# A change to a kernel

A Trainium2 kernel in raw Bass. Each change is traced through the code before it is run; then its result is given, and at the end why.

## The inputs

From the reference program:

~~~python
D_MODEL = 1024
BATCH = 1
SEQ = 256
DEPTH = 2
GRID_W = 64
CTX_LEN = 256
D_FF = 2816
CONV_WIDTH = 31
CONV_PAD = (CONV_WIDTH - 1) // 2
N_Q_HEADS = 16
N_KV_HEADS = 4
HEAD_DIM = 64
WINDOW = 128
BLOCK = 128
ROPE_BASE = 10000.0
NORM_EPS = 1e-6
N_MOD = 9
N_CONV_LAYERS = (DEPTH + 1) // 2
N_ATTN_LAYERS = DEPTH // 2
Q_DIM = N_Q_HEADS * HEAD_DIM
KV_DIM = N_KV_HEADS * HEAD_DIM
N_HEADS = D_MODEL // HEAD_DIM
MOBA_HEADS = N_HEADS // 2
DIL_HEADS = N_HEADS - MOBA_HEADS
MOBA_BLOCK = 256
MOBA_TOPK = 3
MOBA_QCHUNK = 16
DIL_PAIRS = ((128, 1), (512, 4), (2048, 16))
DIL_BLOCK = 128
NSA_HEADS = N_HEADS
NSA_GROUPS = 4
NSA_HPG = NSA_HEADS // NSA_GROUPS
NSA_CMP_LEN = 32
NSA_CMP_STRIDE = 16
NSA_CMP_HIDDEN = 2 * HEAD_DIM
NSA_SEL_BLOCK = 64
NSA_SEL_TOPN = 16
NSA_WINDOW = 512
NSA_WIN_BLOCK = 128
NSA_QCHUNK = 32
NSA_FORCE = 1.0e6
REL_BUCKETS = 32
REL_MAX_DIST = 2048
FFN_HIDDEN = -((-8 * D_MODEL) // (3 * 256)) * 256
PLE_DIM = 256
N_EVEN = (DEPTH + 1) // 2
def setup_inputs(seed=0):
    out = dict(first_inputs(seed))
    for name, value in second_inputs(seed + 1).items():
        if name != "x":
            out[name + "_2"] = value
    return out
def setup_inputs(seed=0):
    import zlib
    import numpy as np
    out = dict(_drawn_inputs(seed))
    spreads = {}
    factors = {'conv_pw1_b': 8.0,
     'conv_dw_b': 5.316,
     'conv_ln_b': 7.179,
     'conv_pw2_b': 4.038,
     'attn_sink': 8.0,
     'norm_mix_2': 8.0,
     'norm_ffn_2': 5.176,
     'norm_ple_2': 200.0,
     'qn_moba_2': 8.0,
     'kn_moba_2': 8.0,
     'qn_dil_2': 8.0,
     'kn_dil_2': 8.0,
     'qn_nsa_2': 8.0,
     'kn_cmp_2': 100.314,
     'kn_slc_2': 8.0,
     'kn_win_2': 8.0,
     'cmp_k_pos_2': 8.0,
     'cmp_k_b1_2': 64.0,
     'cmp_k_b2_2': 187.564,
     'cmp_v_pos_2': 24.371,
     'cmp_v_b1_2': 200.0,
     'cmp_v_b2_2': 64.0}
    for name, (base, spread) in spreads.items():
        noise = np.random.default_rng([zlib.crc32(name.encode()), seed]).standard_normal(out[name].shape)
        drawn = base * np.exp(spread * noise) if base else spread * noise
        out[name] = jnp.asarray(drawn.astype(out[name].dtype))
    for name, factor in factors.items():
        out[name] = (out[name] * factor).astype(out[name].dtype)
    return out
~~~

## The kernel

This version passes the check below. Parts that the changes do not touch are left out, as marked.

~~~python
from contextlib import ExitStack
import numpy as np
import concourse.bass as bass
from concourse import mybir
F32 = mybir.dt.float32
F32R = mybir.dt.float32r
ALU = mybir.AluOpType
ACT = mybir.ActivationFunctionType
AX = mybir.AxisListType
P = 128
D = 1024
DT = D // P
S = 256
HID = 2816
HT = HID // P
NH, HD, NKV = 16, 64, 4
SLAB_K, SLAB_N = 8, 256
SLAB = SLAB_K * SLAB_N
FIRST, SECOND = slice(0, SLAB // 2), slice(SLAB // 2, SLAB)
# ... lines 20 to 59 left out
def small_constants():
    i = np.arange(P)
    ident = np.eye(P)
# ... lines 63 to 71 left out
    pick = np.zeros((P, 4))
# ... lines 73 to 86 left out
VCOL = {}
_at = 0
for _name, _n in VECTORS:
    VCOL[_name] = _at
    _at += _n
NVEC = _at
NCONST = 4 * P + 2 * NCMP + 4
class Stage:
    def __init__(self, kind, slabs=0, T=S, mod=None, layer=0, ada=0, gate=None, how=None, gain=None, what=None):
        self.kind, self.slabs, self.T, self.mod, self.layer = kind, slabs, T, mod, layer
        self.ada, self.gate, self.how, self.gain, self.what = ada, gate, how, gain, what
        self.late, self.feeds, self.norm = False, None, None
def ffn_stages(layer, tokens, ada=0, mod=None):
    return [Stage("up", 22 + ada, T=tokens, ada=ada), Stage("down", 12, T=tokens, mod=mod)]
def make_plan():
    st = [Stage("start"), Stage("ada", 10)]
    both = 2 * S
    for layer in range(2):
# ... lines 105 to 113 left out
        if layer == 0:
            st += [Stage("pw1", 8, T=both), Stage("conv"), Stage("pw2", 4, T=both, mod=1),
# ... lines 116 to 118 left out
                   Stage("down", 12, T=both, mod=2)]
        else:
            st += [Stage("qkv", 6), Stage("att", what="window"), Stage("wo", 4, T=S, mod=1),
                   Stage("norm", T=S, how="mod", mod=2)]
            st += ffn_stages(1, S, mod=2)
    st += [Stage("norm", T=S, how="final")]
# ... lines 125 to 131 stand in the diff
        st += [Stage("wo", 4, T=S, mod=None),
               Stage("norm", T=S, how="gain", gain=VCOL["norm_ffn"] + DT * layer)]
        st += ffn_stages(layer, S)
        st.insert(-1, Stage("pleload", layer=layer))
        st += [Stage("pleproj", 1, layer=layer), Stage("norm", T=S, how="gain", gain=VCOL["norm_ple"] + DT * layer),
               Stage("plegate", 4, layer=layer)]
# ... lines 138 to 144 left out
def plan_with_counts():
    at = dict(up=0, rs=0, add=0, n=0, m=0, u=0, h=0, sq=0, sum=0, std=0, g=0, q=0, att=0, qk=0, gp=0, ple=0)
    plan = make_plan()
    made, before = 0, None
    for st in plan:
        st.made = made
        st.add0, st.up0, st.rs0 = at["add"], at["up"], at["rs"]
        st.n0, st.m0, st.g0, st.q0, st.qk0, st.att0 = at["n"], at["m"], at["g"], at["q"], at["qk"], at["att"]
        st.gp0, st.ple0 = at["gp"], at["ple"]
# ... lines 154 to 160 stand in the diff
            at["q"] += st.ada
        elif st.kind == "ada":
            at["q"] += st.slabs
        elif st.kind == "norm":
            st.items = 2 * DT if (st.how == "mod" and st.T == 2 * S) else DT
            st.shared = st.how == "gain" and not st.late
# ... lines 167 to 184 left out
        if st.kind in ("down", "pw2", "wo", "ada"):
            at["sq"] += 4
            at["add"] += 4
        if st.kind in ("norm", "conv"):
# ... lines 189 to 192 left out
        if st.kind not in ("mods", "pleload", "pleproj"):
# ... lines 194 to 200 left out
def freed(m):
    return 2 + m // 2
# ... lines 203 to 218 left out
def across(ap, n, at=1):
# ... lines 220 to 222 left out
def build(nc, slabs_d, x_d, vec_d, const_d, w2_d, tab_d, hot_d, rope_d, mask_d, p_d, out_d, stop_after=None):
# ... lines 224 to 226 left out
        end.kind = "end"
# ... lines 228 to 232 left out
    with ExitStack() as ctx:
        def sb(name, shape, dt=F32, where=ctx):
            return where.enter_context(nc.sbuf_tensor(name, shape, dt))
        def sem(name):
            return ctx.enter_context(nc.semaphore(name))
        x = sb("x", [P, DT, 2 * S])
        hhi = sb("hhi", [P, DT, 2 * S], F32R)
        hlo = sb("hlo", [P, DT, 2 * S], F32R)
        raw = sb("raw", [P, 2, SLAB])
        whi = sb("whi", [P, 2, SLAB], F32R)
        wlo = sb("wlo", [P, 2, SLAB], F32R)
# ... lines 244 to 249 left out
        mA = sb("mA", [P, 3, DT, 2])
        mB = sb("mB", [P, 3, DT, 2])
# ... lines 252 to 258 stand in the diff
        junk = sb("junk", [P, 1])
        junk_act = sb("junk_act", [P, 1])
# ... lines 261 to 278 left out
        with ExitStack() as at:
# ... lines 280 to 283 left out
            vt = sb("vt", [P, 2048], F32, at)
            sc = sb("sc", [P, 4, 512], F32, at)
            pT = sb("pT", [P, 2, 512], F32, at)
# ... lines 287 to 309 left out
        ident = const[:, 0:P]
# ... lines 311 to 313 left out
        pick = const[0:36, NCONST - 4:NCONST]
# ... lines 315 to 318 left out
        acc = ctx.enter_context(nc.psum_tensor("acc", [P, 2, 2, 512], F32))
        Mod = ctx.enter_context(nc.psum_tensor("Mod", [P, 512], F32))
        B = [Mod] + [ctx.enter_context(nc.psum_tensor(f"bank{i}", [P, 512], F32)) for i in (5, 6, 7)]
# ... lines 322 to 324 left out
        hi_half = sem("hi_half")
        hi_ready = sem("hi_ready")
        lo_half = sem("lo_half")
        lo_ready = sem("lo_ready")
        half_used = sem("half_used")
        slab_used = sem("slab_used")
        acc_free = [sem("acc_free0"), sem("acc_free1")]
# ... lines 332 to 335 left out
        eps_ready = sem("eps_ready")
        line_pe = sem("line_pe")
        c_ready = sem("c_ready")
        row_ready = sem("row_ready")
        row_turned = sem("row_turned")
# ... lines 341 to 383 left out
        pt_ready = sem("pt_ready")
# ... lines 385 to 397 left out
        mods_read = sem("mods_read")
        stored = sem("stored")
        block = ctx.enter_context(nc.Block())
        def x_final(eng, st):
            m = st.m0
            if m:
                eng.wait_ge(acc_free[0], 1 + (m + 1) // 2)
                eng.wait_ge(acc_free[1], 1 + m // 2)
# ... lines 406 to 412 left out
        def raw_of(n, cols):
            return ada_raw[:, n - 2, cols] if 2 <= n < 2 + EXTRA else raw[:, n % 2, cols]
        def place(st, k):
            return (k // 2, k % 2) if st.items == 2 * DT else (k, 0)
# ... lines 417 to 422 stand in the diff
            if st.how == "mod":
                g = mA[:, st.mod, c, s:s + 1]
            elif st.how == "gain":
                g = vec[:, st.gain + c:st.gain + c + 1]
# ... lines 427 to 454 left out
        @block.gpsimd
# ... lines 456 to 462 stand in the diff
            pool.sem_inc(s_free, 4)
            pool.sem_inc(pv_done, 2)
            pool.sem_inc(o_lo, 2)
            pool.sem_inc(pt_ready, 2)
# ... lines 467 to 470 left out
            pool.wait_ge(eps_ready, 3)
# ... lines 472 to 487 left out
            for st in plan:
                if st.kind == "norm" and st.shared:
                    norm_share(st)
                if st.kind == "down" and not skewed:
                    skewed = True
                    pool.wait_ge(slab_used, st.n0)
                    pool.dma_start(skew_d, bass.AP(lines_d.tensor, 0, [[0, P], [1, NH * 768]])).then_inc(skew_done, 16)
# ... lines 495 to 499 left out
                if st.kind == "qknorm":
                    go += 1
                    pool.wait_ge(pool_go, go)
                    ab = st.slabs == 8
                    pool.wait_ge(skew_done, 16)
                    pool.dma_start(bt[:, 0:8, :], bias_rows(range(0, 8), 0)).then_inc(bias_landed, 16)
                    pool.dma_start(bt[:, 8:16, :], bias_rows(range(8, 16), 1 if ab else 0)).then_inc(bias_landed, 16)
                    if not ab:
                        nc.gpsimd.memset(Vm[:, :, :], 0.0).then_inc(vm_zero, 1)
                        nc.gpsimd.memset(Pc[:, :, :, :], 0.0).then_inc(vm_zero, 1)
                        nc.gpsimd.memset(sc[:, :, :], 0.0).then_inc(vm_zero, 1)
# ... lines 511 to 521 left out
        def _(act):
            step = Steps(act, act_step)
# ... lines 524 to 537 stand in the diff
            spares = iter(range(32))
            def preload(func):
                at = next(spares)
                nc.scalar.activation(spare[:, at:at + 1], eps[:, :], func)
            def start(st):
                act.wait_ge(vec_landed, 16)
                act.wait_ge(eps_ready, 3)
                step.done(nc.scalar.activation(cs[:, :, 0], vec[:, VCOL["c"]:VCOL["c"] + DT], ACT.Silu))
                step.done(nc.scalar.activation(cs[:, :, 1], vec[:, VCOL["c_ctx"]:VCOL["c_ctx"] + DT], ACT.Silu))
                nc.scalar.activation(c4[:, :, 0:2], cs[:, :, :], ACT.Copy).then_inc(c_ready, 1)
                hi(0)
# ... lines 549 to 558 stand in the diff
                        act.wait_ge(sum_done, st.sum0 + c - 1)
                    nc.scalar.activation(sq[:, c % 2, 0:st.T], x[:, c, 0:st.T], ACT.Square).then_inc(sq_ready, 1)
# ... lines 561 to 563 left out
                    .then_inc(std_ready, 1)
            def ada(st):
# ... lines 566 to 574 stand in the diff
                            act.wait_ge(sq_added, st.add0 + g + 1)
                            nc.scalar.activation(sq[:, :, :], x[:, 2 * g:2 * g + 2, :], ACT.Square)\
                                .then_inc(sq_ready, 1)
            def up_late(st):
                n, m = st.n0, st.m0
                with act.Fori(0, 11) as i:
                    nc.scalar.activation(junk_act[:, :], eps[:, :], ACT.Silu)
                    hi(n + 2, i, 2)
                    act.wait_ge(acc_free[m % 2], freed(m) + i)
# ... lines 584 to 587 left out
                    nc.scalar.activation(ghi[:, bass.ds(2 * i, 2), 0:S], prod[:, :, 0:S], ACT.Copy).then_inc(g_hi, 1)
            def up(st):
# ... lines 590 to 594 left out
                for first, count, per in ((0, both, 4), (both, 11 - both, 2)):
# ... lines 596 to 599 left out
                    with act.Fori(0, count) as i:
# ... lines 601 to 607 left out
                        act.wait_ge(slab_used, n + per // 2 + i * per)
                        act.wait_ge(acc_free[(m + 1) % 2], room(m + 1) + i)
                        nc.scalar.activation(gate_sb[:, :, 0:st.T], acc[:, m % 2, :, 0:st.T], ACT.Silu)\
                            .then_inc(acc_free[m % 2], 1)
# ... lines 612 to 615 left out
                        act.wait_ge(acc_free[(m + 1) % 2], freed(m + 1) + i)
                        nc.scalar.activation(ghi[:, bass.ds(2 * first + 2 * i, 2), 0:st.T], prod[:, :, 0:st.T],
                                             ACT.Copy).then_inc(g_hi, 1)
            def residual(st):
                ks = st.slabs // 4
                def half(i):
                    for c in range(2):
                        for kk in range(ks):
                            if kk == ks - 1:
                                m = st.m0 + c
                                act.wait_ge(acc_free[m % 2], freed(m) + i)
# ... lines 627 to 696 left out
            def pw1(st):
# ... lines 698 to 719 left out
            def conv(st):
# ... lines 721 to 726 left out
                for j in PE_TILES:
                    ins = nc.scalar.activation(v[:, j, :], conv_out(j), ACT.Identity,
                                               bias=vec[:, VCOL["dw_b"] + j:VCOL["dw_b"] + j + 1])
                    if j != PE_TILES[0]:
                        ins.then_inc(acc_free[(j - PE_TILES[0]) // 2], 1)
# ... lines 732 to 741 left out
                for c in range(DT):
# ... lines 743 to 747 left out
                    nc.scalar.activation(hhi[:, c, :], sq[:, c % 2, :], ACT.Copy).then_inc(h_hi, 1)
            def qkv(st):
                for c in range(6):
                    n, m = st.n0 + c, st.m0 + c
                    act.wait_ge(slab_used, n + 1)
# ... lines 753 to 759 left out
                    ins.then_inc(acc_free[m % 2], 1)
                    hi(n + 2)
            def qknorm(st):
                n, m = st.n0, st.m0
                with act.Fori(0, st.slabs // 2) as i:
                    for c in range(2):
                        act.wait_ge(slab_used, n + c + 1 + 2 * i)
                        nc.scalar.activation(QK[:, bass.ds(4 * i + 2 * c, 2), :], acc[:, (m + c) % 2, :, 0:S], ACT.Copy)
                        nc.scalar.activation(sq[:, c, :], acc[:, (m + c) % 2, :, 0:S], ACT.Square)\
                            .then_inc(acc_free[(m + c) % 2], 1)
                        hi(n + c + 2, i, 2)
                    for c in range(2):
                        act.wait_ge(sum_done, st.sum0 + c + 1 + 2 * i)
# ... lines 773 to 787 stand in the diff
                    act.wait_ge(slab_used, n + 1)
                    a = acc[:, m % 2, :, 0:S]
                    if c < 2:
                        for half in range(2):
# ... lines 792 to 801 left out
                    ins.then_inc(acc_free[m % 2], 1)
                    hi(n + 2)
            def cmp_(st):
                for kv in range(2):
                    act.wait_ge(cmp_dve, kv + 1)
                    nc.scalar.activation(bhi[:, kv], blk[:, kv], ACT.Copy).then_inc(blk_hi, 1)
                for kv in range(2):
                    m = st.m0 + kv
                    act.wait_ge(slab_used, st.n0 + kv + 1)
                    hi(st.n0 + kv + 2)
                    nc.scalar.activation(hid[:, kv, :, :].rearrange("p a b -> p (a b)"), acc[:, m % 2, 0, 0:64],
                                         ACT.Gelu_apprx_tanh, bias=vec[:, VCOL["cmp_b1"] + kv:VCOL["cmp_b1"] + kv + 1])\
                        .then_inc(acc_free[m % 2], 1)
# ... lines 815 to 825 left out
                for g in range(NKV):
                    act.wait_ge(cmp_pe, 8 + g)
                    nc.scalar.activation(PcT[:, g, :, :], B[1 + g % 2][:, 0:256], ACT.Copy).then_inc(cmp_act, 1)
# ... lines 829 to 842 left out
            def att(st):
                if st.what != "ab":
                    copy_k(st)
                A0 = 32 * st.att0
                def exps(u):
                    act.wait_ge(m_ready, A0 + u + 1)
                    sp = stt4[:, u % 4]
                    keys = 512 if st.what == "window" else P * (u % 2 + 1)
                    for s in range(2 if st.what == "nsa" else 1):
                        ins = nc.scalar.activation(sc[:, u % 4, keys * s:keys * (s + 1)],
                                                   sc[:, u % 4, keys * s:keys * (s + 1)], ACT.Exp,
                                                   bias=sp[:, 2 + s:3 + s], accum_out=sp[:, 4 + s:5 + s])
                    if st.what == "window":
# ... lines 856 to 876 stand in the diff
            def pleload(st):
                act.wait_ge(p_landed, 16 * (st.layer + 1))
                nc.scalar.activation(phi, ptok[:, :, :], ACT.Copy).then_inc(p_split, 1)
            def pleproj(st):
                for half, used in enumerate((half_used, slab_used)):
                    m = st.m0 + half
                    act.wait_ge(used, st.n0 + 1)
                    nc.scalar.activation(pp[:, 4 * half:4 * half + 4, :],
                                         acc[:, m % 2].rearrange("p a (b t) -> p (a b) t", t=S), ACT.Copy)\
                        .then_inc(acc_free[m % 2], 1)
                hi(st.n0 + 2)
            def plegate(st):
                for c in range(4):
                    m = st.m0 + c
                    g = gate_sb[:, :, (c % 2) * S:(c % 2 + 1) * S]
                    act.wait_ge(acc_free[m % 2], freed(m))
# ... lines 893 to 899 stand in the diff
                    run[st.kind](st)
        @block.vector
        def _(dve):
            step = Steps(dve, dve_step)
            def lo(n, i=0, per=0, halves=(0, 1)):
                if n >= NS:
                    return
                for half in halves:
                    cols, ready, low = ((FIRST, hi_half, lo_half), (SECOND, hi_ready, lo_ready))[half]
                    dve.wait_ge(ready, n + 1 + i * per)
                    nc.vector.tensor_tensor(wlo[:, n % 2, cols], raw_of(n, cols),
                                            whi[:, n % 2, cols].bitcast(F32), ALU.subtract).then_inc(low, 1)
# ... lines 912 to 930 left out
            def ada(st):
                for n in range(2, 12):
# ... lines 933 to 939 left out
                    if n == 9:
                        mods(plan[2], st.q0 + 8)
                        nc.vector.memset(junk[:, :], 0.0).then_inc(mods_read, 1)
                    if n == 10:
                        inverse(opening)
            def mods(st, rows=None):
                if st is plan[2] and rows is None:
                    return
                dve.wait_ge(row_turned, (rows or st.q0) // 2)
# ... lines 949 to 965 left out
            def norm(st):
# ... lines 967 to 975 left out
                def low(k):
                    c, s = place(st, k)
                    cols = slice(S * s, S * s + S)
# ... lines 979 to 1051 left out
            def residual(st):
# ... lines 1053 to 1065 left out
                def half(i):
# ... lines 1067 to 1124 left out
            def pw1(st):
# ... lines 1126 to 1132 left out
                for i in range(4):
# ... lines 1134 to 1148 left out
                    ins.then_inc(acc_free[b], 1)
                    lo(st.n0 + 3 + 2 * i)
            def conv(st):
# ... lines 1152 to 1172 left out
            def qkv(st):
# ... lines 1174 to 1187 left out
            def qknorm(st):
                let_pool_load()
                n = st.n0
                with dve.Fori(0, st.slabs // 2) as i:
# ... lines 1192 to 1194 left out
                    for c in range(2):
                        dve.wait_ge(std_ready, st.std0 + c + 1 + 2 * i)
                        step.done(nc.vector.reciprocal(prod[:, c, :], prod[:, c, :]))
                        tiles = QK[:, bass.ds(2 * c + 4 * i, 2), :]
                        nc.vector.scalar_tensor_tensor(
                            tiles, tiles, vec[:, bass.ds(st.gain + c + 2 * i, 1)],
# ... lines 1201 to 1210 stand in the diff
            def cmp_(st):
                dve.wait_ge(acc_free[st.m0 % 2], room(st.m0))
                dve.wait_ge(acc_free[(st.m0 + 1) % 2], room(st.m0 + 1))
# ... lines 1214 to 1256 left out
            def att(st):
                A0 = 32 * st.att0
# ... lines 1259 to 1274 left out
                def biased(u):
                    q, b = u % 2, u % 4
                    sp = stt4[:, b]
                    keys = 512 if win else P * (q + 1)
                    dve.wait_ge(s_ready, A0 + u + 1)
                    dve.wait_ge(t_ready, A0 + u + 1)
# ... lines 1281 to 1286 left out
                    dve.wait_ge(s_free, 4 + A0 + u + 1)
# ... lines 1288 to 1295 left out
                def normalised(u):
                    q, b = u % 2, u % 4
                    sp = stt4[:, b]
                    dve.wait_ge(e_ready, A0 + u + 1)
# ... lines 1300 to 1306 left out
                    keys = 512 if win else P * (q + 1)
# ... lines 1308 to 1311 left out
                def out_lo(pair):
                    dve.wait_ge(o_hi, A0 // 4 + pair + 1)
                    nc.vector.tensor_tensor(olo[:, pair, :], acc[:, pair % 2, 0, 0:S],
                                            ohi[:, pair, :].bitcast(F32), ALU.subtract).then_inc(o_lo, 1)
                for u in range(LEAD):
                    biased(u)
                for u in range(UNITS):
# ... lines 1319 to 1324 stand in the diff
            def pleload(st):
                dve.wait_ge(p_split, 2 * st.layer + 1)
                nc.vector.tensor_tensor(plo, ptok[:, :, :], phi.bitcast(F32), ALU.subtract).then_inc(p_split, 1)
            def pleproj(st):
                lo(st.n0 + 2)
            def plegate(st):
                dve.wait_ge(rs_ready, st.rs0)
                for c in range(4):
                    n, m = st.n0 + c, st.m0 + c
                    gate = gate_sb[:, :, (c % 2) * S:(c % 2 + 1) * S]
                    dve.wait_ge(slab_used, n + 1)
                    nc.vector.tensor_tensor(gate, acc[:, m % 2, :, 0:S], across(rs[:, 0:S], 2), ALU.mult)\
                        .then_inc(acc_free[m % 2], 1)
                    dve.wait_ge(ple_gate, st.ple0 + c + 1)
                    t = ub[:, 2 * (c % 2):2 * (c % 2) + 2, :]
                    step.done(nc.vector.tensor_tensor(t, gate, pp[:, 2 * c:2 * c + 2, :], ALU.mult))
                    xx = x[:, 2 * c:2 * c + 2, 0:S]
# ... lines 1342 to 1348 stand in the diff
                    run[st.kind](st)
        @block.tensor
        def _(pe):
# ... lines 1352 to 1357 left out
            def slab_there(n, i=0, per=0):
                pe.wait_ge(lo_half, n + 1 + i * per)
            def second_half(n, i=0, per=0):
                pe.wait_ge(lo_ready, n + 1 + i * per)
            def set_free(m, i=0, per=0):
                pe.wait_ge(acc_free[m % 2], room(m) + i * (per // 2))
            def tiles_of(n, m, op, T, i=0, per=0, k0=0, nk=SLAB_K, first=True, last=True, paced=None,
                         mid=None):
                for k in range(nk):
                    if k == SLAB_K // 2:
                        ins.then_inc(half_used, 1)
# ... lines 1369 to 1379 left out
            def tokens_of(n, m, count, cols=SLAB_N, i=0, per=0):
                for tt in range(count):
                    o = acc[:, m % 2, tt, 0:cols] if count == 2 else \
                        acc[:, m % 2, tt // 2, SLAB_N * (tt % 2):SLAB_N * (tt % 2) + SLAB_N]
                    for k in range(SLAB_K):
                        ks = slice(P * tt, P * tt + P)
                        a = k * SLAB_N
                        if k == SLAB_K // 2:
                            if tt == 0:
                                second_half(n, i, per)
                            if tt == count - 1:
                                ins.then_inc(half_used, 1)
                        nc.tensor.matmul(o, hhi[:, k, ks], whi[:, n % 2, a:a + cols], start=(k == 0), stop=False)
                        nc.tensor.matmul(o, hlo[:, k, ks], whi[:, n % 2, a:a + cols], start=False, stop=False)
                        ins = nc.tensor.matmul(o, hhi[:, k, ks], wlo[:, n % 2, a:a + cols], start=False,
                                               stop=(k == SLAB_K - 1))
                return ins
# ... lines 1397 to 1403 left out
            def ada_slab(n, q, i, per):
                slab_there(n, i, per)
                for k in range(SLAB_K):
                    if k == SLAB_K // 2:
                        ins.then_inc(half_used, 1)
                        second_half(n, i, per)
                    cols = slice(k * SLAB_N, (k + 1) * SLAB_N)
                    for half, w in enumerate((whi, wlo)):
# ... lines 1412 to 1422 stand in the diff
                    pe.wait_ge(sq_ready, st.sq0 + c + 1)
                    nc.tensor.matmul(sums[:, 0:st.T], ones, sq[:, c % 2, 0:st.T], start=(c == 0), stop=(c == DT - 1))\
                        .then_inc(sum_done, 1)
            def added_sums(st):
                pe.wait_ge(sq_added, st.add0 + 1)
                for c in range(2):
# ... lines 1429 to 1442 stand in the diff
                    return
# ... lines 1444 to 1449 left out
            def half_pair(st, c, n, m, i, per):
                slab_there(n, i, per)
                set_free(m, i, 2)
                tiles_of(n, m, (hhi, hlo), st.T, i, per, paced=st if c == 0 else None).then_inc(slab_used, 1)
            def up_late(st):
# ... lines 1455 to 1457 left out
                tiles_of(n, m, (hhi, hlo), S, paced=st, mid=st.norm).then_inc(slab_used, 1)
                half_pair(st, 1, n + 1, m + 1, 0, 2)
                with pe.Fori(0, 10) as i:
                    for c in range(2):
                        slab_there(n + 2 + c, i, 2)
                        set_free(m + 2 + c, i, 2)
                        tiles_of(n + 2 + c, m + c, (hhi, hlo), S, i, 2).then_inc(slab_used, 1)
# ... lines 1465 to 1482 left out
            def pw1(st):
# ... lines 1484 to 1486 left out
            def residual(st):
# ... lines 1488 to 1496 left out
                with pe.Fori(0, 2) as i:
                    for c in range(2):
                        m = st.m0 + c
                        set_free(m, i, 2)
                        for kk in range(ks):
# ... lines 1502 to 1504 left out
                            tiles_of(n, m, op, st.T, i, 2 * ks, SLAB_K * kk, nk, kk == 0, kk == ks - 1,
                                     paced=st if st.kind == "pw2" and c == 0 else None).then_inc(slab_used, 1)
            def conv(st):
# ... lines 1508 to 1525 left out
                pe.wait_ge(acc_free[0], 1 + (m + 1) // 2)
                pe.wait_ge(acc_free[1], 1 + m // 2)
# ... lines 1528 to 1534 left out
            def qkv(st):
                for c in range(6):
# ... lines 1537 to 1543 left out
                    ins.then_inc(slab_used, 1)
                for j in range(5):
                    t = QK[:, 2 * j:2 * j + 2, :] if j < 4 else kraw[:, :, 0:S]
                    pe.wait_ge(acc_free[(st.m0 + j) % 2], freed(st.m0 + j))
                    if j >= 2:
                        pe.wait_ge(rope_done, j - 1)
                    nc.tensor.matmul(B[1 + j % 2][:, :], rot, t, start=True, stop=True).then_inc(rot_done, 1)
            def qknorm(st):
                n, m = st.n0, st.m0
                with pe.Fori(0, st.slabs // 2) as i:
                    for c in range(2):
                        slab_there(n + c, i, 2)
                        set_free(m + c, i, 2)
                        tiles_of(n + c, m + c, (hhi, hlo), S, i, 2, paced=None if c else st).then_inc(slab_used, 1)
                    for c in range(2):
# ... lines 1559 to 1570 stand in the diff
                    slab_there(n)
                    set_free(m)
                    ins = tiles_of(n, m, (hhi, hlo), S) if c < 2 else tokens_of(n, m, 2, SLAB_N if c < 4 else 48)
                    ins.then_inc(slab_used, 1)
            def cmp_(st):
                for kv in range(2):
# ... lines 1577 to 1581 left out
                    for k in range(16):
                        if k == 8:
                            ins.then_inc(half_used, 1)
# ... lines 1585 to 1587 left out
                    ins.then_inc(slab_used, 1)
                pe.wait_ge(acc_free[st.m0 % 2], freed(st.m0))
                nc.tensor.matmul(B[1][:, 0:64], w2[:, 0:P], hid[:, 0, :, :].rearrange("p a b -> p (a b)"),
                                 start=True, stop=True).then_inc(cmp_pe, 1)
                pe.wait_ge(acc_free[(st.m0 + 1) % 2], freed(st.m0 + 1))
# ... lines 1593 to 1597 left out
                nc.tensor.matmul(B[2][:, 0:64], headones, kcsq[:, :], start=True, stop=True).then_inc(cmp_pe, 1)
                pe.wait_ge(cmp_dve, 4)
                pe.wait_ge(qk_done, 2 + st.qk0)
                for q, ncol in ((0, 7), (1, NCMP)):
                    for par in range(2):
                        bank = B[(1, 2, 3, 0)[2 * q + par]]
                        rows = slice(64 * par, 64 * par + 64)
# ... lines 1605 to 1617 left out
            def att(st):
                A0 = 32 * st.att0
# ... lines 1620 to 1622 left out
                if st.what != "ab":
                    pe.wait_ge(kd_dve, 2 if nsa else 1)
                    pe.wait_ge(kd_act, 2 if nsa else 1)
# ... lines 1626 to 1631 stand in the diff
                    keys = 512 if win else P * (q + 1)
                    pe.wait_ge(s_free, A0 + u + 1)
                    for s in range(2 if nsa else 1):
                        if win:
                            kk = kd[rows, 2 * g:2 * g + 2, :].rearrange("p a b -> p (a b)")
                        elif nsa:
                            kk = kd[rows, 4 * s + g, 0:keys]
                        else:
                            kk = QK[rows, 8 + tile, 0:keys]
                        ins = nc.tensor.matmul(B[u % 4][:, keys * s:keys * s + keys], QK[rows, tile, P * q:P * q + P],
                                               kk, start=True, stop=True)
                    ins.then_inc(s_ready, 1)
# ... lines 1644 to 1653 stand in the diff
                    rows = slice(HD * (u // 2 % 2), HD * (u // 2 % 2) + HD)
                    o = acc[rows, pair % 2, 0, P * q:P * q + P]
                    if u % 4 == 0:
                        pe.wait_ge(o_lo, A0 // 4 + pair + 1)
                    pe.wait_ge(pt_ready, 2 + A0 + u + 1)
# ... lines 1659 to 1675 left out
                for u in range(UNITS):
                    if u + LEAD < UNITS:
                        scores(u + LEAD)
# ... lines 1679 to 1684 stand in the diff
                slab_there(st.n0)
                for half in range(2):
                    m = st.m0 + half
                    set_free(m)
                    if half:
# ... lines 1690 to 1695 left out
                    ins.then_inc(slab_used if half else half_used, 1)
            def plegate(st):
                for c in range(4):
                    slab_there(st.n0 + c)
# ... lines 1700 to 1706 stand in the diff
                    run[st.kind](st)
def slabs_of(w):
    K, N = w.shape
    n = -(-N // SLAB_N)
# ... lines 1711 to 1759 left out
def vectors(z):
# ... lines 1761 to 1765 left out
    parts = dict(
# ... lines 1767 to 1772 left out
        qk_gain_ab=np.concatenate([h(g) for g in gains_ab], 1),
# ... lines 1774 to 1778 left out
def arrays_of(z):
# ... lines 1780 to 1783 left out
    out = dict(
        slabs=stream(z), x_in=tok.reshape(2 * S, DT, P).transpose(2, 1, 0), vec=vectors(z),
# ... lines 1786 to 1798 left out
~~~

## The check

Each version is built for the chip and then run in the instruction-level simulator with its race detector on. The run must end, and the outputs must be finite and agree with the reference within bounds. A version can fail by a data race, a semaphore race, a deadlock, NaN or inf, wrong values, a read of memory that it has not written, or a refusal by the build. The simulator fills memory that was never written with NaN and refuses most reads of bytes that still belong to an earlier tile.

## Change 1, to the kernel above

~~~diff
--- before.py
+++ after.py
@@ -125,7 +125,7 @@
     for layer in range(2):
         st += [Stage("norm", T=S, how="gain", gain=VCOL["norm_mix"] + DT * layer)]
         if layer == 0:
-            st += [Stage("qknorm", 8, gain=VCOL["qk_gain_ab"]), Stage("vab", 4), Stage("att", what="ab")]
+            st += [Stage("qknorm", 8, gain=VCOL["qk_gain_ab"]), Stage("att", 4, what="ab")]
         else:
             st += [Stage("qknorm", 6, gain=VCOL["qk_gain_nsa"]), Stage("nsakv", 5), Stage("cmp", 2),
                    Stage("att", what="nsa")]
@@ -154,7 +154,7 @@
         st.u0, st.h0, st.sq0, st.sum0, st.std0 = at["u"], at["h"], at["sq"], at["sum"], at["std"]
         at["n"] += st.slabs
         groups = dict(up=22, pw1=8, down=4, pw2=4, wo=4, plegate=4, pleproj=2, conv=2, cmp=2)
-        at["m"] += st.slabs if st.kind in ("qkv", "qknorm", "vab", "nsakv") else groups.get(st.kind, 0)
+        at["m"] += st.slabs if st.kind in ("qkv", "qknorm", "nsakv", "att") else groups.get(st.kind, 0)
         if st.kind == "up":
             at["g"] += 11
             at["gp"] += 11 if st.late else 0
@@ -252,7 +252,7 @@
         mG = sb("mG", [P, 3, DT, 2])
         cs = sb("cs", [P, DT, 2])
         c4 = sb("c4", [P, DT, 4], F32R)
-        arow = sb("arow", [36, SLAB_N])
+        arow = sb("arow", [36, 2, SLAB_N])
         eps = sb("eps", [P, 1])
         tab = sb("tab", [33, NH])
         gb = sb("gb", [P, DT, 2])
@@ -417,6 +417,9 @@
         def conv_out(j):
             e = j - PE_TILES[0]
             return acc[:, e // 2, e % 2, :]
+        v_bank = acc[:, 0, 1, :]
+        def turn_bank(st, u):
+            return acc[:, 1, 1, :] if st.what == "ab" else acc[:, u % 2, 1, :]
         def scaled_row(engine, st, k):
             c, s = place(st, k)
             cols = slice(S * s, S * s + S)
@@ -456,7 +459,7 @@
         def _(pool):
             nc.gpsimd.memset(eps[:, :], EPS).then_inc(eps_ready, 1)
             nc.gpsimd.memset(tab[:, :], 1.0).then_inc(eps_ready, 1)
-            nc.gpsimd.memset(arow[:, :], 0.0).then_inc(eps_ready, 1)
+            nc.gpsimd.memset(arow[:, :, :], 0.0).then_inc(eps_ready, 1)
             pool.sem_inc(acc_free[0], 1)
             pool.sem_inc(acc_free[1], 1)
             pool.sem_inc(qk_done, 2)
@@ -524,14 +527,15 @@
             act.dma_start(vec[:, :], vec_d).then_inc(vec_landed, 16)
             act.dma_start(const[:, :], const_d).then_inc(const_landed, 16)
             act.dma_start(w2[:, :], w2_d).then_inc(const_landed, 16)
-            def hi(n, i=0, per=0):
+            def hi(n, i=0, per=0, halves=(0, 1)):
                 if n >= NS:
                     return
                 if 2 <= n < 2 + EXTRA:
                     act.wait_ge(ada_landed[n - 2], 16)
                 else:
                     act.wait_ge(slab_landed[n % 2], landed(n) + i * (8 * per))
-                for cols, used, ready in ((FIRST, half_used, hi_half), (SECOND, slab_used, hi_ready)):
+                for half in halves:
+                    cols, used, ready = ((FIRST, half_used, hi_half), (SECOND, slab_used, hi_ready))[half]
                     if n >= 2:
                         act.wait_ge(used, n - 1 + i * per)
                     nc.scalar.activation(whi[:, n % 2, cols], raw_of(n, cols), ACT.Copy).then_inc(ready, 1)
@@ -549,10 +553,10 @@
                 hi(1)
             def ada_row(n, q, i, per):
                 act.wait_ge(slab_used, n + 1 + i * per)
-                if q >= 2:
-                    act.wait_ge(row_turned, q // 2 + i)
+                if q >= 4:
+                    act.wait_ge(row_turned, q // 2 - (1 if per == 0 else 0) + i)
                 at = 32 * (q % 2)
-                nc.scalar.activation(arow[at:at + 4, :], B[2 + q % 2][0:4, 0:SLAB_N], ACT.Copy).then_inc(row_ready, 1)
+                nc.scalar.activation(arow[at:at + 4, q // 2 % 2 if per == 0 else 0, :], B[2 + q % 2][0:4, 0:SLAB_N], ACT.Copy).then_inc(row_ready, 1)
             def squares(st, first, last):
                 for c in range(first, last):
                     if c >= 2:
@@ -566,9 +570,9 @@
                 for p in range(st.slabs // 2):
                     for c in range(2):
                         hi(st.n0 + 2 * p + c + 2)
-                        ada_row(st.n0 + 2 * p + c, st.q0 + 2 * p + c, 0, 0)
                         if p == 4 and c == 0:
                             root(opening)
+                        ada_row(st.n0 + 2 * p + c, st.q0 + 2 * p + c, 0, 0)
                     if p in (1, 2):
                         act.wait_ge(x_landed, 16)
                         for g in (2 * p - 2, 2 * p - 1):
@@ -773,15 +777,6 @@
                         act.wait_ge(qk_done, st.qk0 + c + 1 + 2 * i)
                         nc.scalar.activation(prod[:, c, :], B[1 + c][:, :], ACT.Sqrt, bias=eps[:, 0:1],
                                              scale=1.0 / HD).then_inc(std_ready, 1)
-            def vab(st):
-                with act.Fori(0, 2) as i:
-                    for c in range(2):
-                        m = st.m0 + c
-                        act.wait_ge(slab_used, st.n0 + c + 1 + 2 * i)
-                        nc.scalar.activation(
-                            vt[:, :].rearrange("p (a b) -> p a b", a=2)[:, :, bass.ds(512 * i + 256 * c, S)],
-                            acc[:, m % 2, :, 0:S], ACT.Copy).then_inc(acc_free[m % 2], 1)
-                        hi(st.n0 + c + 2, i, 2)
             def nsakv(st):
                 for c in range(5):
                     n, m = st.n0 + c, st.m0 + c
@@ -856,21 +851,34 @@
                         sink = VCOL["sink"] + u // 2
                         ins = nc.scalar.activation(sp[:, 6:7], vec[:, sink:sink + 1], ACT.Exp, bias=sp[:, 2:3])
                     ins.then_inc(e_ready, 1)
+                def value_rows(c):
+                    m = st.m0 + c
+                    act.wait_ge(slab_used, st.n0 + c + 1)
+                    nc.scalar.activation(vt[:, :].rearrange("p (a b) -> p a b", a=2)[:, :, S * c:S * c + S],
+                                         v_bank.rearrange("p (a b) -> p a b", a=2), ACT.Copy)\
+                        .then_inc(acc_free[m % 2], 1)
                 def copied(u):
                     keys = 512 if st.what == "window" else P * (u % 2 + 1) * (2 if st.what == "nsa" else 1)
                     act.wait_ge(t_ready, 4 + A0 + u + 1)
                     act.wait_ge(pv_done, A0 + u + 1)
-                    nc.scalar.activation(pT[:, u % 2, 0:keys], acc[:, u % 2, 1, 0:keys], ACT.Copy)\
+                    nc.scalar.activation(pT[:, u % 2, 0:keys], turn_bank(st, u)[:, 0:keys], ACT.Copy)\
                         .then_inc(pt_ready, 1)
                 def out_hi(pair):
                     act.wait_ge(pv_done, 2 + A0 + 4 * pair + 4)
                     nc.scalar.activation(ohi[:, pair, :], acc[:, pair % 2, 0, 0:S], ACT.Copy).then_inc(o_hi, 1)
+                ab = st.what == "ab"
+                if ab:
+                    value_rows(0)
                 for u in range(LEAD):
                     exps(u)
                 for u in range(UNITS):
+                    if ab and u % 8 == 0 and u:
+                        value_rows(u // 8)
                     copied(u)
                     if u + LEAD < UNITS:
                         exps(u + LEAD)
+                    if ab and u % 8 in (2, 5):
+                        hi(st.n0 + u // 8 + 2, halves=(u % 8 // 5,))
                     if u % 4 == 1 and u > 4:
                         out_hi(u // 4 - 1)
                 out_hi(DT - 1)
@@ -893,7 +901,7 @@
                     nc.scalar.activation(g, g, ACT.Sigmoid).then_inc(ple_gate, 1)
                     hi(st.n0 + c + 2)
             run = dict(start=start, ada=ada, up=up, down=residual, pw2=residual, wo=residual, norm=norm, pw1=pw1,
-                       conv=conv, qkv=qkv, qknorm=qknorm, vab=vab, nsakv=nsakv, cmp=cmp_, att=att,
+                       conv=conv, qkv=qkv, qknorm=qknorm, nsakv=nsakv, cmp=cmp_, att=att,
                        pleload=pleload, pleproj=pleproj, plegate=plegate)
             for st in plan:
                 if st.kind in run:
@@ -1201,10 +1209,6 @@
                             prod[:, c, :].rearrange("p (a b) -> p a b", a=2), ALU.mult, ALU.mult)\
                             .then_inc(qk_done, 1)
                 step.end(2, st.slabs // 2)
-            def vab(st):
-                with dve.Fori(0, 2) as i:
-                    lo(st.n0 + 2, i, 2)
-                    lo(st.n0 + 3, i, 2)
             def nsakv(st):
                 for c in range(5):
                     lo(st.n0 + c + 2)
@@ -1319,6 +1323,8 @@
                     normalised(u)
                     if u + LEAD < UNITS:
                         biased(u + LEAD)
+                    if st.what == "ab" and u % 8 in (3, 6):
+                        lo(st.n0 + u // 8 + 2, halves=(u % 8 // 6,))
                     if u % 4 == 2 and u > 4:
                         out_lo(u // 4 - 1)
                 out_lo(DT - 1)
@@ -1342,7 +1348,7 @@
                     nc.vector.tensor_tensor(xx, xx, t, ALU.add).then_inc(ple_added, 1)
                     lo(n + 2)
             run = dict(start=start, ada=ada, mods=mods, up=up, down=residual, pw2=residual, wo=residual, norm=norm,
-                       pw1=pw1, conv=conv, qkv=qkv, qknorm=qknorm, vab=vab, nsakv=nsakv, cmp=cmp_, att=att,
+                       pw1=pw1, conv=conv, qkv=qkv, qknorm=qknorm, nsakv=nsakv, cmp=cmp_, att=att,
                        pleload=pleload, pleproj=pleproj, plegate=plegate)
             for st in plan:
                 if st.kind in run:
@@ -1412,11 +1418,12 @@
                         ins = nc.tensor.matmul(B[2 + q % 2][0:4, 0:SLAB_N], c4[:, k, :], w[:, n % 2, cols],
                                                start=(k + half == 0), stop=(k + half == SLAB_K))
                 ins.then_inc(slab_used, 1)
-            def ada_turn(q, i):
+            def ada_turn(q, i, half=0):
                 pe.wait_ge(row_ready, q + 2 + 2 * i)
                 pair = Mod[:, bass.ds(4 * q + 8 * i, 8)].rearrange("p (a t s) -> p a t s", a=2, t=2)
                 for t in range(2):
-                    ins = nc.tensor.matmul(pair[:, :, t, :], arow[:, P * t:P * t + P], pick, start=True, stop=True)
+                    ins = nc.tensor.matmul(pair[:, :, t, :], arow[:, half, P * t:P * t + P], pick, start=True,
+                                           stop=True)
                 ins.then_inc(row_turned, 1)
             def square_sums(st, first, last):
                 for c in range(first, last):
@@ -1429,14 +1436,15 @@
                     ins = nc.tensor.matmul(sums[:, 0:st.T], ones, prod[:, c, 0:st.T], start=(c == 0), stop=(c == 1))
                 ins.then_inc(sum_done, 1)
             def ada(st):
-                for p in range(st.slabs // 2):
-                    for c in range(2):
-                        ada_slab(st.n0 + 2 * p + c, st.q0 + 2 * p + c, 0, 0)
-                    if p == 4:
-                        pe.wait_ge(mods_read, 1)
-                    ada_turn(st.q0 + 2 * p, 0)
-                    if p == 3:
+                for n in range(st.slabs):
+                    ada_slab(st.n0 + n, st.q0 + n, 0, 0)
+                    if n in (2, 4, 6):
+                        ada_turn(st.q0 + n - 2, 0, (n - 2) // 2 % 2)
+                    if n == 7:
                         added_sums(opening)
+                        ada_turn(st.q0 + 6, 0, 1)
+                pe.wait_ge(mods_read, 1)
+                ada_turn(st.q0 + 8, 0, 0)
                 pe.wait_ge(lines_ready, 2)
             def norm(st):
                 if st is opening:
@@ -1559,12 +1567,6 @@
                         pe.wait_ge(acc_free[(m + c) % 2], freed(m + c) + i)
                         nc.tensor.matmul(B[1 + c][:, :], headones, sq[:, c, :], start=True, stop=True)\
                             .then_inc(sum_done, 1)
-            def vab(st):
-                with pe.Fori(0, 2) as i:
-                    for c in range(2):
-                        slab_there(st.n0 + c, i, 2)
-                        set_free(st.m0 + c, i, 2)
-                        tokens_of(st.n0 + c, st.m0 + c, 2, SLAB_N, i, 2).then_inc(slab_used, 1)
             def nsakv(st):
                 for c in range(5):
                     n, m = st.n0 + c, st.m0 + c
@@ -1626,6 +1628,29 @@
                 if nsa:
                     pe.wait_ge(cmp_act, 8)
                     pe.wait_ge(vm_landed, 64)
+                ab = st.what == "ab"
+                def value_step(c, step):
+                    n = st.n0 + c
+                    half, tt, k = step // 8, step // 4 % 2, 4 * (step // 8) + step % 4
+                    if step == 0:
+                        slab_there(n)
+                        if c:
+                            pe.wait_ge(acc_free[(st.m0 + c - 1) % 2], freed(st.m0 + c - 1))
+                    if step == 8:
+                        second_half(n)
+                    o = v_bank[:, S * tt:S * tt + S]
+                    a, rows = k * SLAB_N, slice(P * tt, P * tt + P)
+                    nc.tensor.matmul(o, hhi[:, k, rows], whi[:, n % 2, a:a + S], start=(step == 0), stop=False)
+                    nc.tensor.matmul(o, hlo[:, k, rows], whi[:, n % 2, a:a + S], start=False, stop=False)
+                    ins = nc.tensor.matmul(o, hhi[:, k, rows], wlo[:, n % 2, a:a + S], start=False,
+                                           stop=(step % 8 == 7))
+                    if step == 7:
+                        ins.then_inc(half_used, 1)
+                    if step == 15:
+                        ins.then_inc(slab_used, 1)
+                if ab:
+                    for step in range(16):
+                        value_step(0, step)
                 def scores(u):
                     q, tile, g = u % 2, u // 4, u // 8
                     rows = slice(HD * (u // 2 % 2), HD * (u // 2 % 2) + HD)
@@ -1644,10 +1669,10 @@
                 def turned(u):
                     q = u % 2
                     pe.wait_ge(p_ready, A0 + u + 1)
-                    pe.wait_ge(pt_ready, A0 + u + 1)
+                    pe.wait_ge(pt_ready, A0 + u + (2 if ab else 1))
                     nt = 4 if win else (q + 1) * (2 if nsa else 1)
                     for j in range(nt):
-                        ins = nc.tensor.transpose(acc[:, q, 1, P * j:P * j + P], sc[:, u % 4, P * j:P * j + P], ident)
+                        ins = nc.tensor.transpose(turn_bank(st, u)[:, P * j:P * j + P], sc[:, u % 4, P * j:P * j + P], ident)
                     ins.then_inc(t_ready, 1)
                 def values(u):
                     q, pair, g = u % 2, u // 4, u // 8
@@ -1679,6 +1704,9 @@
                     turned(u)
                     if u:
                         values(u - 1)
+                    if ab and u < 24:
+                        value_step(1 + u // 8, 2 * (u % 8))
+                        value_step(1 + u // 8, 2 * (u % 8) + 1)
                 values(UNITS - 1)
             def pleproj(st):
                 pe.wait_ge(p_split, 2 * st.layer + 2)
@@ -1700,7 +1728,7 @@
                     set_free(st.m0 + c)
                     tiles_of(st.n0 + c, st.m0 + c, (hhi, hlo), S, paced=None if c else st).then_inc(slab_used, 1)
             run = dict(start=start, ada=ada, norm=norm, up=up, pw1=pw1, down=residual, pw2=residual, wo=residual,
-                       conv=conv, qkv=qkv, qknorm=qknorm, vab=vab, nsakv=nsakv, cmp=cmp_, att=att,
+                       conv=conv, qkv=qkv, qknorm=qknorm, nsakv=nsakv, cmp=cmp_, att=att,
                        pleproj=pleproj, plegate=plegate)
             for st in plan:
                 if st.kind in run:
~~~

### Trace

**Step 1. The hunks.**
- Plan: `vab` goes, its 4 slabs move into `Stage("att", 4, what="ab")`, and `at["m"]` counts `att` slabs.
- `arow` becomes `[36, 2, SLAB_N]`, and its memset follows.
- New `v_bank = acc[:, 0, 1, :]`; `turn_bank` gives `acc[:, 1, 1, :]` for `ab`.
- ACT `hi` gains `halves`. `ada_row` waits on `row_turned` only for `q >= 4` and picks an `arow` slot. `root(opening)` moves before `ada_row` at p=4. `vab` is removed.
- ACT `att`: `value_rows`, `copied` reading `turn_bank`, half-wise `hi`.
- DVE: `vab` is removed, half-wise `lo` is added in `att`.
- PE: `ada_turn` gains `half`, and `ada` defers its turns. `vab` is removed. `value_step` is added, `turned` waits one further on `pt_ready`, and value steps run in the unit loop.

**Step 2. Counts.** `qknorm` has 8 slabs, then `att` has 4, so n0 and m0 advance as before. The other `att` stages have `slabs=0` and add nothing. `acc_free[m % 2]` gets one increment per c=0..3 from `value_rows`, the same number of results as four `vab` groups. The totals that `wo` sees are unchanged.

**Step 3. `arow` slots.** ACT, q=0..9: slots are `q // 2 % 2` = 0,0,1,1,0,0,1,1,0,0. Slot 0 is rewritten at q=4 after `row_turned` >= 1, slot 1 at q=6 after 2, slot 0 at q=8 after 3. PE turns use half 0 for q=0, half 1 for q=2, half 0 for q=4, half 1 for q=6, half 0 for q=8. These match. With `per != 0` the wait is still `q // 2 + i` on slot 0, which is closed by the count itself. Pool's memset covers both slots before `eps_ready` 3, which ACT awaits.

**Step 4. The banks behind `ada_row`.** `ada_slab` for q writes `B[2 + q % 2][0:4, 0:SLAB_N]` and ACT's `ada_row` reads the same bank. Which PE wait protects the bank before it is rewritten two slabs later?

Formerly PE ran slab 0, slab 1, `ada_turn(0)`, and that turn's `pe.wait_ge(row_ready, q + 2 + 2 * i)` meant row_ready >= 2. Both reads were complete before slab 2.

Now PE runs, with n0 = q0 = 0:
- n=0: writes `B[2]`.
- n=1: writes `B[3]`.
- n=2: `ada_slab(2, 2, 0, 0)` writes `B[2]`, and only then `ada_turn(0, 0, 0)` waits row_ready >= 2.

The waits inside `ada_slab` are all printed: `slab_there(n)` = `lo_half >= 3` and `second_half` = `lo_ready >= 3`. Neither is `row_ready`.

Could `lo_half` 3 carry the order indirectly? ACT's trip p=0, c=0 is `hi(2)` and then `ada_row(0, 0, 0, 0)`. `hi(2)` waits half_used >= 1 and slab_used >= 1, and gives `hi_half` 3 and `hi_ready` 3. DVE's `lo(2)` waits those and gives `lo_half` 3 and `lo_ready` 3. All of this can happen with `ada_row(0)` still behind `hi(2)` on ACT's queue. FIFO order puts the earlier `hi` before the row copy, never the reverse. So slab 2's first matmul, with start set, may write `B[2]` while, or before, ACT copies rows 0 to 3 of it.

**Step 5. Other edges for that pair.** `slab_used` for slab 1 is PE's own. `row_turned` cannot help, since turn 0 comes after slab 2. The squares ACT issues come after `ada_row(3)`, which needs slab 3, so `lo(2)` cannot have waited on them. DVE lines 933 to 939 are not printed. A signal that could close the gap there is `row_ready` awaited before `lo(2)`, and no printed line shows it.

At n=3 `B[3]` is safe, because turn 0 has just waited row_ready >= 2. At n=4 `B[2]` is written again with PE having seen only 2, while `ada_row(2)` gives 3; `hi(4)` again precedes `ada_row(2)` on ACT. n=6 has the same pattern. At n=8, turn 6 at n=7 waited row_ready >= 8, so both banks are free. The exposure is at n=2, 4 and 6.

The Trainium skill's PSUM page says a TensorE write and a ScalarE read of one bank and quadrant at once are a collision, which the hardware neither arbitrates nor stalls. Both accesses lie in partitions 0 to 3 of one bank.

**Step 6. `ada` liveness.** DVE's `mods(plan[2], 8)` at n=9 waits row_turned >= 4, which is turn q=6, at n=7. PE's later `mods_read` wait comes after slabs 8 and 9. `ada_row(8)` waits row_turned 3. No cycle shows in the printed lines.

**Step 7. `value_step` accumulation.** Steps 0-3 take tt=0, k=0-3; 4-7 tt=1, k=0-3; 8-11 tt=0, k=4-7; 12-15 tt=1, k=4-7. Only step 0 has start, which clears the whole bank's bits, so step 4 overwrites columns 256-511 and later ones add. This is the PSUM page's single `first_mm` idiom with disjoint columns. `half_used` fires after step 7 and `slab_used` after step 15, once each per slab.

**Step 8. Attention banks.** `v_bank` and the turn bank are separate from the output banks `acc[:, pair % 2, 0]`. `turned(u)` waits `pt_ready` A0+u+2; Pool gives 2 up front, so `copied(u-1)` is complete. For c=1..3, step 0 waits `freed(m0+c-1)`, which is `value_rows(c-1)`. For c=0, `qknorm`'s PE waits on `freed(m + c) + i` already covered both sets.

**Step 9. Trips and slabs.** PE does c=1 at u=0..7, c=2 at 8..15, c=3 at 16..23. ACT's `value_rows(1)` stands before `copied(8)`, and `values(8)` waits `copied(8)`, so `vt` columns 256-511 are there. `hi(n0+2)` comes at u=2 and 5, `lo` at 3 and 6, and use begins at u=8. The last, `hi(n0+5)`, at 26 and 29, follows slab n0+3's end at u=23. No wait cycle appears. Whether `ohi`/`olo` share bytes with `hhi`/`hlo` stands in lines left out and is not judged.

**Step 10. Weighing.** The attention half holds on the printed lines. In the first stage, slab 2 rewrites `B[2]` with no edge from `ada_row(0)`'s read. It is unordered on every schedule and is met before anything else new. Wrong modulation values could follow, but the race detector should report first. Forecast: a data race on PSUM bank `B[2]`.

Verdict before the run: it fails with a data race (chance of passing: 9 in 100).

### Result

The version failed with a data race.

~~~text
PsumBankConflict: PSUM bank conflict (core 0): PE WRITE(bank6) and the earlier Activation READ(bank6) both use PSUM bank 6, partitions 0-31, and nothing orders them: the earlier instruction is Activation instruction #13 and engine PE is only synchronized with Activation instructions through #11.
Prior Instruction I-197 : ACT Activation wait:S[slab_used]>=1 out=[dt.float32@arow_set:[[512, 4], [1, 256]]] in=[dt.float32@bank6_set:[[512, 4], [1, 256]], 0, 1, 0] func=ActivationFunctionType.Copy  update:S[row_ready]++1
Current Instruction I-7019 :  PE Matmult wait:S[lo_half]>=3 out=[dt.float32@bank6_set:[[512, 4], [1, 256]]] in=[dt.float32r@whi_set:[[4096, 128], [1, 256]], dt.float32r@c4_set:[[32, 128], [1, 4]]] start_tensor_calc=True stop_tensor_calc=False tile_size=(128, 32) tile_position=(0, 0) 
~~~

## Trying a fix

Step 4 found it. `bank6` is `B[2]`; Activation #13, I-197, is `ada_row` for q=0, and I-7019, waiting `lo_half` >= 3, opens slab 2. PE needs `row_ready` >= q-1 before slab q; the same wait mends n=4 and n=6, which step 5 lists.

~~~diff
--- before.py
+++ after.py
@@ -1438,4 +1438,6 @@
             def ada(st):
                 for n in range(st.slabs):
+                    if n >= 2:
+                        pe.wait_ge(row_ready, st.q0 + n - 1)
                     ada_slab(st.n0 + n, st.q0 + n, 0, 0)
                     if n in (2, 4, 6):
~~~

`row_ready` n-1 counts the row copy of slab n-2, so each bank is read before its rewrite. That copy's own waits are for slab n-2 and, from q=4, for turns already issued, and no wait cycle shows. The turns keep their places. The remaining risk is a fault hidden until now in the attention half: `ohi` and `olo` are written while `value_step` still reads `hhi` and `hlo`, and whether their bytes overlap is not printed. Passing is likelier than not. Chance of passing: 80 in 100.

The patched version stopped with an error in the simulator.

~~~text
RuntimeError: I-10918: start=False matmul into acc outside an open accumulation group in that PSUM bank (none started, already stopped, or the data belongs to another group): missing start=True?
~~~

### A second try, on top of the first

The first fault is gone; another that it hid now shows. I-10918 is a `start=False` matmul into `acc`; the message does not name the step. In `value_step`, `start=(step == 0)` opens the group in `v_bank`, and `stop=(step % 8 == 7)` closes it at step 7, with tt=1 and k=3. Step 8 then adds k=4 to tt=0 with no group open; likely I-10918 is that matmul. Step 7 of the trace checked the written bits and passed over the stop. This repair keeps each group open over its whole sum. Moving the stop to step 15 would leave two column ranges under one start. Taking all eight k of tt=0, then of tt=1, as `tokens_of` does, gives each range its own start and makes the present stop right.

~~~diff
--- before.py
+++ after.py
@@ -1634,18 +1634,18 @@
                 def value_step(c, step):
                     n = st.n0 + c
-                    half, tt, k = step // 8, step // 4 % 2, 4 * (step // 8) + step % 4
+                    tt, k = step // 8, step % 8
                     if step == 0:
                         slab_there(n)
                         if c:
                             pe.wait_ge(acc_free[(st.m0 + c - 1) % 2], freed(st.m0 + c - 1))
-                    if step == 8:
+                    if step == 4:
                         second_half(n)
                     o = v_bank[:, S * tt:S * tt + S]
                     a, rows = k * SLAB_N, slice(P * tt, P * tt + P)
-                    nc.tensor.matmul(o, hhi[:, k, rows], whi[:, n % 2, a:a + S], start=(step == 0), stop=False)
+                    nc.tensor.matmul(o, hhi[:, k, rows], whi[:, n % 2, a:a + S], start=(k == 0), stop=False)
                     nc.tensor.matmul(o, hlo[:, k, rows], whi[:, n % 2, a:a + S], start=False, stop=False)
                     ins = nc.tensor.matmul(o, hhi[:, k, rows], wlo[:, n % 2, a:a + S], start=False,
                                            stop=(step % 8 == 7))
-                    if step == 7:
+                    if step == 11:
                         ins.then_inc(half_used, 1)
                     if step == 15:
~~~

Steps 0 to 7 and 8 to 15 become two closed groups; the second start clears bits, not the finished data. k=4 is first read at step 4, after `second_half`, and k=3 last at step 11, where `half_used` now rises. Within the unit loop both halves of a slab are split before its trip begins, and `hi` waits on earlier slabs, so no cycle appears. Unprinted overlaps of `ohi` and `olo` with the operands remain the main risk. Chance of passing: 82 in 100.

The patched version passed the check.

The run confirms that the patched version passes in the simulator, with the bank order and the regrouped `value_step` together; it was not run on a chip. The `row_ready` wait cures the race: it adds order at n=2, and at n=4 and 6 unless the DVE lines left out already gave it there, and it repeats known order at the other slabs. The regrouping answers the simulator's group rule and gives up an earlier release: `half_used` now rises after twelve steps instead of eight. That I-10918 is step 8's matmul remains an inference. Step 4's first matmul began the second column range with `start=False`; the regrouping gives that range its own start too.

## Why change 1 failed

The first rule comes from the Trainium skill's PSUM page: TensorE and ScalarE accesses to one bank and quadrant need an order. In the passing kernel `ada_turn(st.q0 + 2 * p, 0)` stood after every two slabs, and its `row_ready` wait covered both copies. On a chip such an overlap is not arbitrated, raises `PSUM_COLLISION` and mostly gives the reader wrong data.

The second rule is the simulator's: in this kernel a `start=False` matmul needs an open accumulation group in its bank, so the stop belongs on the group's last matmul. Before the change, `vab` called `tokens_of`, which gave each token tile its own start at k=0 and its stop at k=7. The same page says that `last_mm` has no observable effect on hardware, so by that page the early stop alone would not spoil the sums on a chip.

The trace in hindsight. Steps 4 and 5 decided it, and the first run bore them out. The exposed places recount as n=2, 4 and 6: PE has seen `row_ready` 0, 2 and 4 where 1, 3 and 5 are needed. The first run shows n=2; the other two were not reached in the failing version. They rest on the DVE lines left out: a wait there on ACT's squares, which follow `ada_row(3)` and `ada_row(5)`, ahead of `lo(4)` or `lo(6)` would already order them.

Step 7 is right about the written bits, but it passed over the stop at step 7 of `value_step`, after which steps 8 to 15 still add. Step 10's word that the attention half holds on the printed lines is therefore false for the check: the second run stopped with an accumulation group error in `acc`, which the first fault had hidden.

The first result settles Step 5's doubt about the DVE lines left out: they gave no order for this pair. Step 9 left `ohi`/`olo` sharing open; the pass of the patched version shows no conflict there in the simulator.

To carry over. When a consumer step is deferred past the next producer, list every order its wait supplied, including the reuse of the PSUM bank that the copy reads, and check that at least one remaining wait is ordered after that copy, directly or through other engines. When an accumulation is split into interleaved steps, trace its stop flag as well as its start.
